# A change to a kernel

A Trainium2 kernel in raw Bass. Each change is traced through the code before it is run; then its result is given, and at the end why.

## The inputs

From the reference program:

~~~python
D_MODEL = 1024
BATCH = 1
SEQ = 4096
DEPTH = 1
DEC_BATCH = 8
DEC_SEQ = 8
PAST_LEN = 1024
PAGE_SIZE = 128
HEAD_DIM = 64
ROT_DIM = HEAD_DIM // 4
ROPE_THETA = 500000.0
EPS = 1e-6
A_HEADS = 6
A_KV_HEADS = 2
DILATED_PATTERNS = ((128, 1), (512, 4), (2048, 16))
WIN_MAX = max(w for w, _ in DILATED_PATTERNS)
B_HEADS = 6
B_KV_HEADS = 2
IDX_HEADS = 8
IDX_DIM = 64
TOPK_MAX = 256
Q_BLOCK = 128
C_HEADS = 4
MEM_LEN = 256
A_Q = A_HEADS * HEAD_DIM
A_KV = A_KV_HEADS * HEAD_DIM
B_Q = B_HEADS * HEAD_DIM
B_KV = B_KV_HEADS * HEAD_DIM
C_Q = C_HEADS * HEAD_DIM
MIX_WIDTH = A_Q + B_Q + C_Q
SPLIT_SIZES = (A_Q, A_KV, A_KV, A_Q, B_Q, B_KV, B_KV, IDX_HEADS * IDX_DIM, IDX_DIM, IDX_HEADS, B_Q, C_Q, C_Q)
SPLIT_POINTS = tuple(int(v) for v in np.cumsum(SPLIT_SIZES)[:-1])
IN_WIDTH = sum(SPLIT_SIZES)
kernel_name = 'hymba_dilated_dsa_memory_step'
_drawn_inputs = setup_inputs
def setup_inputs(seed: int = 0) -> dict:
    key = jax.random.key(seed)
    ks = jax.random.split(key, 20)
    f32 = jnp.float32
    n_pages = PAST_LEN // PAGE_SIZE
    n_phys = (DEC_BATCH * n_pages * 5) // 4
    lw = min(WIN_MAX, PAST_LEN)
    nrm = lambda k, shape, scale=1.0: jax.random.normal(k, shape, f32) * scale
    page_table = jax.random.permutation(ks[10], n_phys)[: DEC_BATCH * n_pages].reshape(DEC_BATCH, n_pages).astype(jnp.int32)
    return {
        'x_prompt': nrm(ks[0], (BATCH, SEQ, D_MODEL)),
        'x_sample': nrm(ks[1], (DEC_BATCH, DEC_SEQ, D_MODEL)),
        'mem_prompt': nrm(ks[2], (BATCH, MEM_LEN, D_MODEL)),
        'cache_win_k': nrm(ks[3], (DEPTH, DEC_BATCH, lw, A_KV_HEADS, HEAD_DIM)),
        'cache_win_v': nrm(ks[4], (DEPTH, DEC_BATCH, lw, A_KV_HEADS, HEAD_DIM)),
        'cache_dsa_k': nrm(ks[5], (DEPTH, n_phys, PAGE_SIZE, B_KV_HEADS, HEAD_DIM)),
        'cache_dsa_v': nrm(ks[6], (DEPTH, n_phys, PAGE_SIZE, B_KV_HEADS, HEAD_DIM)),
        'cache_idx_k': nrm(ks[7], (DEPTH, n_phys, PAGE_SIZE, IDX_DIM)),
        'cache_mem_k': nrm(ks[8], (DEPTH, DEC_BATCH, MEM_LEN, C_HEADS, HEAD_DIM)),
        'cache_mem_v': nrm(ks[9], (DEPTH, DEC_BATCH, MEM_LEN, C_HEADS, HEAD_DIM)),
        'page_table': page_table,
        'g_in': 1.0 + nrm(ks[11], (DEPTH, D_MODEL), 0.01),
        'w_in': nrm(ks[12], (DEPTH, D_MODEL, IN_WIDTH), D_MODEL ** -0.5),
        'w_out': nrm(ks[13], (DEPTH, MIX_WIDTH, D_MODEL), MIX_WIDTH ** -0.5),
        'g_mem': 1.0 + nrm(ks[14], (DEPTH, D_MODEL), 0.01),
        'w_mem_kv': nrm(ks[15], (DEPTH, D_MODEL, 2 * C_Q), D_MODEL ** -0.5),
        'g_final': 1.0 + nrm(ks[16], (D_MODEL,), 0.01),
    }
def setup_inputs(seed=0):
    import zlib
    import numpy as np
    out = dict(_drawn_inputs(seed))
    spreads = {}
    factors = {'g_in': 5.516, 'g_mem': 5.765, 'g_final': 5.715}
    for name, (base, spread) in spreads.items():
        noise = np.random.default_rng([zlib.crc32(name.encode()), seed]).standard_normal(out[name].shape)
        drawn = base * np.exp(spread * noise) if base else spread * noise
        out[name] = __import__('jax').numpy.asarray(drawn.astype(out[name].dtype))
    for name, factor in factors.items():
        out[name] = (out[name] * factor).astype(out[name].dtype)
    return out
~~~

## The kernel

This version passes the check below. Parts that the changes do not touch are left out, as marked.

~~~python
import math
from contextlib import ExitStack
import numpy as np
import concourse.bass as bass
from concourse import mybir
F32 = mybir.dt.float32
BF16 = mybir.dt.bfloat16
U16 = mybir.dt.uint16
I32 = mybir.dt.int32
ALU = mybir.AluOpType
ACT = mybir.ActivationFunctionType
AX = mybir.AxisListType
P = 128
D = 1024
SEQ = 4096
NT = SEQ // P
NSEQ = 8
TDEC = 8
NDEC = NSEQ * TDEC
# ... lines 20 to 22 left out
HD = 64
MEM = 256
EPS = 1e-6
TOPK = 256
KD = D // P
SCALE = HD ** -0.5
IDX_SCALE = HD ** -0.5 * 8 ** -0.5
NEG = -1.0e30
# ... lines 31 to 127 stand in the diff
        def sb(name, shape, dt=F32):
            return ctx.enter_context(nc.sbuf_tensor("t_" + name, shape, dt))
        def sem(name):
            return ctx.enter_context(nc.semaphore("t_" + name))
        w = sb("w", [P, KD, ZW])
        g = sb("g", [P, KD])
        ident = sb("ident", [P, P])
        rope = sb("rope", [P, NT + 1, 2 * ROT])
        x = sb("x", [P, 2, D])
        junk = sb("junk", [P, D])
        ssq, ms, sd, rstd = (sb(n, [P, 2]) for n in ("ssq", "ms", "sd", "rstd"))
        xT = sb("xT", [P, 2, KD, P])
        z = sb("z", [P, 2, ZW])
        turned_a = sb("turned_a", [P, 25, ROT])
        turned_b = sb("turned_b", [P, 25, ROT])
# ... lines 143 to 152 stand in the diff
        x_turned, xT_ready, z_ready, z_out = (sem(n) for n in ("x_turned", "xT_ready", "z_ready", "z_out"))
        rope_step, roped, pairs_packed, z_turned, qT_ready = (
            sem(n) for n in ("rope_step", "roped", "pairs_packed", "z_turned", "qT_ready"))
        gated = sem("gated")
# ... lines 157 to 162 stand in the diff
            both = z[:, p, a:a + 2 * (b - a)].rearrange("q (s r) -> q s r", s=2)[:, :, 0:n * HD]
# ... lines 164 to 173 stand in the diff
                at = bass.ts(t, P)
                zz = z[0:rows, p, :]
                pieces = []
                if sample:
                    pieces += [(outs["win_k_s"], AK, 128), (outs["win_v_s"], AV, 128), (outs["dsa_k_s"], BK, 128),
                               (outs["dsa_v_s"], BV, 128), (outs["idx_k_s"], IK, 64)]
                else:
                    pieces += [(scr["akv"][at, :], AK, 256), (outs["dsa_k"][at, :], BK, 128),
                               (outs["dsa_v"][at, :], BV, 128), (outs["idx_k"][at, :], IK, 64)]
                sp.dma_start(scr["iw"][at, :], z[:, p, IW:IW + 8]).then_inc(z_stored[p], 16)
                for dst, c, n in pieces:
                    sp.dma_start(dst, zz[:, c:c + n]).then_inc(z_stored[p], 16)
                sp.wait_ge(qT_ready, 4 * (2 * u + p + 1))
                sp.dma_start(scr["qkT"][bass.ts(t, P), :], qT[:, p, :]).then_inc(qT_stored[p], 16)
# ... lines 188 to 216 stand in the diff
            sp.wait_ge(z_stored[1], 16 * 8 * NLAST)
        @block.scalar
        def _(act):
            def square(u, p):
                act.wait_ge(x_in[p], 16 * (u + 1))
                act.activation(junk[:, :], x[:, p, :], ACT.Square, accum_out=ssq[:, p:p + 1]).then_inc(squared, 1)
# ... lines 223 to 241 stand in the diff
            def pack(u, p):
                act.wait_ge(roped, 2 * u + p + 1)
                for i, a in ((0, AQ), (3, BQ)):
                    src = z[:, p, a:a + 6 * HD].rearrange("q (s h d) -> q h s d", s=2, h=3)
                    dst = packed[:, p, i:i + 3, :].rearrange("q h (s d) -> q h s d", s=2)
                    act.activation(dst, src, ACT.Copy).then_inc(pairs_packed, 1)
# ... lines 248 to 274 stand in the diff
                dve.wait_ge(squared, 2 * u + p + 1)
                dve.tensor_scalar(ms[:, p:p + 1], ssq[:, p:p + 1], 1.0 / D, EPS, ALU.mult, ALU.add)\
                    .then_inc(mean_done, 1)
# ... lines 278 to 292 stand in the diff
                    n = 16 if pair else 9
                    v = heads(p, AQ, 8, BQ) if pair else heads(p, IQ, 9)
                    ta, tb = turned_a[:, part:part + n, :], turned_b[:, part:part + n, :]
                    if pair:
# ... lines 297 to 306 left out
                    last = dve.tensor_tensor(cut(tb, 8, 16), cut(v, 0, 8), trig(24, 32), ALU.mult)
# ... lines 308 to 312 left out
                dve.tensor_scalar(z[:, p, IW:IW + 8], z[:, p, IW:IW + 8], IDX_SCALE, None, ALU.mult)\
                    .then_inc(roped, 1)
            def qT_out(u, p, start=False):
                for i in range(4):
                    n = 4 if i < 3 else T_N - 12
                    dve.wait_ge(z_turned, 4 * (2 * u + p) + i + 1)
                    if i == 0 and not start:
# ... lines 320 to 352 stand in the diff
                pe.wait_ge(x_in[p], 16 * (u + 1))
                for k in range(KD):
                    if k % 4 == 0 and not start:
                        pe.wait_ge(xT_ready, 2 * (2 * u + p) + k // 4 - 1)
# ... lines 357 to 398 stand in the diff
    def __init__(self, unit, pair, blocks, kind, last):
        self.unit, self.pair, self.blocks, self.kind, self.last = unit, pair, blocks, kind, last
class Unit:
    def __init__(self, kind, which, r, n):
        self.kind, self.which, self.r, self.n = kind, which, r, n
# ... lines 404 to 406 left out
def attend_window(nc, ins, outs, scr):
    units = [Unit("A", which, r, n) for which, d in enumerate(DILATIONS)
             for n in range(SEQ // (P * d)) for r in range(d)]
    units += [Unit("C", 0, 0, t) for t in range(NT)]
    items = [(u, i) for u, U in enumerate(units) for i in range(U.pairs)]
# ... lines 412 to 415 left out
    GROUPS = NT // 8
    FILL = 12
    with ExitStack() as ctx:
        def sb(name, shape, dt=F32):
            return ctx.enter_context(nc.sbuf_tensor("w_" + name, shape, dt))
        def sem(name):
            return ctx.enter_context(nc.semaphore("w_" + name))
        akT, aq, cq = sb("akT", [P, SEQ]), sb("aq", [P, 3, SEQ]), sb("cq", [P, 2, SEQ])
        v = [sb(f"v{d}", [P, NT, P]) for d in DILATIONS]
        ckT, cv = sb("ckT", [P, 2, MEM]), sb("cv", [P, 2, MEM])
        ident, band, none = sb("ident", [P, P]), sb("band", [P, 2 * P]), sb("none", [P, 2 * P])
        S = sb("S", [P, 4, 2, 2 * P])
        PT = sb("PT", [P, 2, 4, P])
        o = sb("o", [P, 3, PW])
        linv = sb("linv", [P, 2, 4])
        SC = [[ctx.enter_context(nc.psum_tensor(f"w_SC{a}{s}", [P, 2 * P], F32)) for s in range(2)]
              for a in range(2)]
        TP = [ctx.enter_context(nc.psum_tensor(f"w_TP{i}", [P, 4, P], F32)) for i in range(2)]
        OP = [ctx.enter_context(nc.psum_tensor(f"w_OP{i}", [P, 8, HD], F32)) for i in range(2)]
        const_in, c_in = sem("const_in"), sem("c_in")
# ... lines 436 to 440 left out
        stored = [sem(f"stored{i}") for i in range(3)]
        block = ctx.enter_context(nc.Block())
        def bank(k, s):
            return SC[k % 2][s][:, :]
        @block.sync
        def _(sp):
            qkT = scr["qkT"]
            sp.dma_start(ident[:, :], ins["ident"]).then_inc(const_in, 16)
            sp.dma_start(band[:, :], ins["band"]).then_inc(const_in, 16)
# ... lines 450 to 466 left out
            sp.dma_start(ckT[:, :, :], scr["mem_kT"].rearrange("p (h n) -> p h n", h=2)).then_inc(c_in, 16)
            sp.dma_start(cv[:, :, :], outs["mem_v"].rearrange("(t p) c -> p t c", p=P)).then_inc(c_in, 16)
# ... lines 469 to 473 left out
        def _(pool):
            pool.memset(none[:, :], 0.0).then_inc(zeroed, 1)
            for u, U in enumerate(units):
                pool.wait_ge(o_out, u + 1)
                if U.kind == "A":
                    d = DILATIONS[U.which]
                    rows = scr["part"][U.which * SEQ:(U.which + 1) * SEQ, :].rearrange("(n p r) c -> n r p c", p=P, r=d)
                    pool.dma_start(rows[U.n, U.r, :, :], o[:, u % 3, :]).then_inc(stored[u % 3], 16)
                else:
                    pool.dma_start(scr["o"][U.n * P:(U.n + 1) * P, 768:1024], o[:, u % 3, 0:4 * HD])\
                        .then_inc(stored[u % 3], 16)
            for i in range(3):
                pool.wait_ge(stored[i], 16 * len(range(i, NU, 3)))
        @block.tensor
        def _(pe):
# ... lines 489 to 516 left out
            def turn(k):
# ... lines 518 to 522 left out
                for b in U.blocks:
                    for s in range(2):
                        mm = pe.transpose(TP[k % 2][:, 2 * b + s, :], S[:, k % 4, s, b * P:(b + 1) * P], ident[:, :])
                mm.then_inc(p_turned, 1)
            def values(k):
# ... lines 528 to 532 left out
                for s in range(2):
                    for b in U.blocks:
# ... lines 535 to 541 left out
                        mm = pe.matmul(OP[u % 2][:, h, :], PT[:, k % 2, 2 * b + s, :], val,
                                       start=(b == U.blocks[0]), stop=(b == 1))
                mm.then_inc(pv_done, 1)
# ... lines 545 to 550 left out
            pe.wait_ge(const_in, 32)
# ... lines 552 to 562 left out
        def _(dve):
            def bias(k):
# ... lines 565 to 567 left out
                if i == 0 and u >= 3:
                    dve.wait_ge(stored[u % 3], 16 * (u // 3))
# ... lines 570 to 598 left out
        def _(act):
# ... lines 600 to 609 left out
            def out(u):
# ... lines 611 to 615 left out
                else:
                    act.wait_ge(inverted, u - (NU - NT) + 1)
                    for h in range(4):
                        mm = act.activation(o[:, u % 3, h * HD:(h + 1) * HD], OP[u % 2][:, h, :], ACT.Copy,
                                            scale=linv[:, u % 2, h:h + 1])
# ... lines 621 to 634 left out
ZS, ZP, ZC, CN, CN_JUNK = 45, 49, 53, 61, 65
# ... lines 636 to 639 left out
def attend_sparse(nc, ins, outs, scr):
# ... lines 641 to 717 left out
    with ExitStack() as ctx:
        def sb(name, shape, dt=F32):
            return ctx.enter_context(nc.sbuf_tensor("p_" + name, shape, dt))
        def sem(name):
            return ctx.enter_context(nc.semaphore("p_" + name))
        ikT, bkT, bv = sb("ikT", [P, SEQ]), sb("bkT", [P, SEQ]), sb("bv", [P, NT, P])
        ident, causal = sb("ident", [P, P]), sb("causal", [P, P])
        iq, iw = sb("iq", [P, 2, 8, P]), sb("iw", [P, 2, 8])
        bq = sb("bq", [P, 2, HEADS, P])
        S = sb("S", [P, 3, SEQ])
# ... lines 728 to 736 left out
        PT = sb("PT", [P, 2, 4, P])
# ... lines 738 to 749 left out
        TP = [ctx.enter_context(nc.psum_tensor(f"p_TP{i}", [P, 4, P], F32)) for i in range(2)]
        OP = [ctx.enter_context(nc.psum_tensor(f"p_OP{i}", [P, 512], F32)) for i in range(2)]
        const_in, cleared, passed = sem("const_in"), sem("cleared"), sem("passed")
# ... lines 753 to 756 left out
        stored = [sem(f"stored{p}") for p in range(2)]
# ... lines 758 to 761 left out
        step, stats, asked, told, picked = (sem(n) for n in ("step", "stats", "asked", "told", "picked"))
        block = ctx.enter_context(nc.Block())
        @block.gpsimd
        def _(pool):
            pool.memset(bq[:, :, :, :], 0.0).then_inc(cleared, 1)
# ... lines 767 to 798 left out
            def store(t):
                sp.wait_ge(o_out, HEADS * (t + 1))
                sp.dma_start(scr["o"][t * P:(t + 1) * P, 384:768], o[:, t % 2, :]).then_inc(stored[t % 2], 16)
# ... lines 802 to 836 left out
            def bank(r):
                if r >= 4:
                    kind, count = ring_users[r - 4]
                    pe.wait_ge({"B": s_biased, "I": relu_done, "U": told}[kind], count)
                return SC[r % 4]
# ... lines 842 to 1218 left out
        def sb(name, shape, dt=F32):
            return ctx.enter_context(nc.sbuf_tensor("d_" + name, shape, dt))
        def sem(name):
            return ctx.enter_context(nc.semaphore("d_" + name))
# ... lines 1223 to 1230 left out
        ident = sb("ident", [P, P])
# ... lines 1232 to 1257 left out
        step, bias_ready, stored = (sem(n) for n in ("step", "bias_ready", "stored"))
        IDX_IN, SMALL_IN = 16 * 13, 16 * 8
        block = ctx.enter_context(nc.Block())
        @block.gpsimd
        def _(pool):
            for tile in (qa, qb):
                pool.memset(tile[:, :, :], 0.0).then_inc(zeroed, 1)
            pool.memset(qc[:, :, :, :], 0.0).then_inc(zeroed, 1)
            pool.memset(vnew[:, :, :, :], 0.0).then_inc(zeroed, 1)
            pool.memset(S[:, :, KEYS:PAST + P], 0.0).then_inc(zeroed, 1)
# ... lines 1268 to 1274 left out
            def store(kind, row, column, head):
                at = {"A": 0, "B": 384, "C": 768}[kind] + head * HD
                sp.dma_start(scr["o"][SEQ:SEQ + R, at:at + HD].rearrange("(n t) d -> t n d", t=TDEC),
                             o[kind][row:row + TDEC, :, column:column + HD]).then_inc(stored, 16)
# ... lines 1279 to 1606 left out
def project_out(nc, ins, outs, scr):
    NLAST = NT // 2
    with ExitStack() as ctx:
        def sb(name, shape, dt=F32):
            return ctx.enter_context(nc.sbuf_tensor("f_" + name, shape, dt))
        def sem(name):
            return ctx.enter_context(nc.semaphore("f_" + name))
        w = sb("w", [P, KD, D])
        gf = sb("gf", [P, D])
        ident = sb("ident", [P, P])
# ... lines 1617 to 1620 left out
        junk = sb("junk", [P, D])
        ssq, ms, sd, rstd = (sb(n, [P, 2]) for n in ("ssq", "ms", "sd", "rstd"))
        tp = [ctx.enter_context(nc.psum_tensor(f"f_tp{i}", [P, 512], F32)) for i in range(2)]
        zp = [ctx.enter_context(nc.psum_tensor(f"f_zp{i}", [P, 512], F32)) for i in range(4)]
        const_in = sem("const_in")
        og_in = [sem(f"og_in{p}") for p in range(2)]
        x_in = [sem(f"x_in{p}") for p in range(2)]
        stored = [sem(f"stored{p}") for p in range(2)]
        shared, weighed, summed = sem("shared"), sem("weighed"), sem("summed")
        mixed, turned, mixT_ready, z_ready, h_ready, norm_act, norm_dve, y_ready = (
            sem(n) for n in ("mixed", "turned", "mixT_ready", "z_ready", "h_ready", "norm_act", "norm_dve",
                             "y_ready"))
        block = ctx.enter_context(nc.Block())
# ... lines 1634 to 1641 left out
        def _(sp):
            def load(u, p, start):
                last = isinstance(u, int) and u == NLAST
                rows, n = (slice(SEQ, SEQ + NDEC), NDEC) if last else (bass.ts(2 * u + p, P), P)
                if not start:
                    sp.wait_ge(turned, 4 * u + 2 * p - 2)
                if last:
                    sp.dma_start(o[0:n, p, :], scr["o"][rows, :]).then_inc(og_in[p], 16)
                else:
                    sp.dma_start(part[:, p, :, :], scr["part"].rearrange("(w t) c -> t w c", w=len(DILATIONS))[rows, :, :])\
                        .then_inc(og_in[p], 16)
                    sp.dma_start(o[:, p, 384:D], scr["o"][rows, 384:D]).then_inc(og_in[p], 16)
                sp.dma_start(gate[0:n, p, :], scr["gate"][rows, :]).then_inc(og_in[p], 16)
                if not start:
                    sp.wait_ge(h_ready, 4 * u + 2 * p - 2)
                src = ins["x_sample"] if last else ins["x_prompt"][rows, :]
                sp.dma_start(x[0:n, p, :], src).then_inc(x_in[p], 16)
# ... lines 1659 to 1669 left out
        def _(pool):
            def store(u, p, start):
                last = isinstance(u, int) and u == NLAST
                pool.wait_ge(y_ready, 2 * u + p + 1)
                if last:
                    pool.dma_start(outs["y_s"], y[0:NDEC, p, :]).then_inc(stored[p], 16)
                else:
                    pool.dma_start(outs["y_p"][bass.ts(2 * u + p, P), :], y[:, p, :]).then_inc(stored[p], 16)
            run(pool, store)
            pool.wait_ge(stored[0], 16 * (NLAST + 1))
            pool.wait_ge(stored[1], 16 * NLAST)
        @block.vector
        def _(dve):
            def combine(u, p):
# ... lines 1684 to 1698 left out
                for d in range(len(DILATIONS)):
                    last = dve.tensor_tensor(out[:, d, :, :], out[:, d, :, :],
# ... lines 1701 to 1714 left out
            def copy(u, p, start):
                for i in range(2):
                    dve.wait_ge(turned, 4 * u + 2 * p + i + 1)
                    if not start and i == 0:
                        dve.wait_ge(z_ready, 4 * u + 2 * p - 2)
                    dve.tensor_copy(mixT[:, p, i * 512:(i + 1) * 512], tp[i][:, :]).then_inc(mixT_ready, 1)
            def residual(u, p, start):
                dve.wait_ge(x_in[p], 16 * (u + 1))
                for i in range(2):
                    dve.wait_ge(z_ready, 4 * u + 2 * p + i + 1)
# ... lines 1725 to 1728 left out
            def norm(u, p):
# ... lines 1730 to 1733 left out
                dve.reciprocal(rstd[:, p:p + 1], sd[:, p:p + 1]).then_inc(norm_dve, 1)
                dve.wait_ge(norm_act, 6 * u + 3 * p + 3)
                dve.tensor_tensor(y[:, p, :], y[:, p, :], gf[:, :], ALU.mult).then_inc(y_ready, 1)
            dve.wait_ge(const_in, 16 * (KD + 2))
# ... lines 1738 to 1767 left out
        def _(act):
            def norm(u, p, start):
                act.wait_ge(h_ready, 4 * u + 2 * p + 2)
                act.activation(junk[:, :], h[:, p, :], ACT.Square, accum_out=ssq[:, p:p + 1]).then_inc(norm_act, 1)
                act.wait_ge(norm_dve, 4 * u + 2 * p + 1)
                act.activation(sd[:, p:p + 1], ms[:, p:p + 1], ACT.Sqrt).then_inc(norm_act, 1)
                if not start:
                    act.wait_ge(stored[p], 16 * u)
                act.wait_ge(norm_dve, 4 * u + 2 * p + 2)
                act.activation(y[:, p, :], h[:, p, :], ACT.Copy, scale=rstd[:, p:p + 1]).then_inc(norm_act, 1)
# ... lines 1778 to 1798 left out
        def _(pe):
            def turn(u, p, start):
                pe.wait_ge(mixed, 2 * u + p + 1)
                for k in range(KD):
                    if k % 4 == 0 and not start:
                        pe.wait_ge(mixT_ready, 4 * u + 2 * p - 1 + k // 4)
                    mm = pe.transpose(tp[k // 4][:, k % 4 * P:(k % 4 + 1) * P], o[:, p, k * P:(k + 1) * P],
                                      ident[:, :])
                    if k % 4 == 3:
                        mm.then_inc(turned, 1)
            def product(u, p, start):
                pe.wait_ge(mixT_ready, 4 * u + 2 * p + 2)
                for i in range(2):
                    if not start:
                        pe.wait_ge(h_ready, 4 * u + 2 * p - 3 + i)
                    for k in range(KD):
                        mm = pe.matmul(zp[2 * p + i][:, :], mixT[:, p, k * P:(k + 1) * P],
                                       w[:, k, i * 512:(i + 1) * 512], start=(k == 0), stop=(k == KD - 1))
                    mm.then_inc(z_ready, 1)
            pe.wait_ge(const_in, 16 * (KD + 2))
# ... lines 1819 to 1837 left out
def shape_tables():
# ... lines 1839 to 1841 left out
    pos = np.concatenate([np.arange(SEQ), PAST + np.arange(NDEC) % TDEC, np.zeros(P - NDEC)]).astype(f)
    ang = pos[:, None] * inv[None, :]
    cos, sin = np.cos(ang).astype(f), np.sin(ang).astype(f)
    rope = np.concatenate([cos, cos, -sin, sin], axis=1).reshape(NT + 1, P, 2 * ROT).transpose(1, 0, 2)
# ... lines 1846 to 1851 left out
    u, t = np.concatenate([by_partition, PAST + np.arange(TDEC)])[None, :], (np.arange(NDEC) % TDEC)[:, None]
    window_s = weight(PAST + t - u)
    row = np.arange(NDEC)
    spread = (row[:, None, None] % TDEC == row % TDEC) & (row // TDEC == np.arange(NSEQ)[:, None])
    spread = np.broadcast_to(spread, (NDEC, NSEQ, NDEC)).reshape(NDEC, -1).astype(f)
    sel = (row[:, None] // TDEC == np.arange(NSEQ))[:, :, None] & (row[:, None] % TDEC == np.arange(48) % TDEC)[:, None, :]
    sel = sel.reshape(NDEC, -1).astype(f)
# ... lines 1859 to 1865 left out
    search = search.reshape(NT, P, 6).transpose(1, 0, 2).astype(f)
# ... lines 1867 to 1870 left out
    causal_s = np.where(np.arange(TDEC)[None, :] <= t, 0.0, NEG).astype(f)
    pow2 = np.tile(2.0 ** -np.arange(SLOW_ROUNDS + 1), (P, 1)).astype(f)
    ranks = np.tile(np.arange(1, 9), (P, 1)).astype(f)
    return {"ident": np.eye(P, dtype=f), "rope": rope, "window_s": window_s, "spread": spread, "sel": sel,
# ... lines 1875 to 1881 stand in the diff
    attend_sampled(nc, ins, outs, scr)
    project_out(nc, ins, outs, scr)
_OUTS = [("y_p", (SEQ, D)), ("y_s", (NDEC, D)),
         ("win_k", (2048, 128)), ("win_v", (2048, 128)), ("win_k_s", (NDEC, 128)), ("win_v_s", (NDEC, 128)),
         ("dsa_k", (SEQ, 128)), ("dsa_v", (SEQ, 128)), ("idx_k", (SEQ, HD)),
         ("dsa_k_s", (NDEC, 128)), ("dsa_v_s", (NDEC, 128)), ("idx_k_s", (NDEC, HD)),
         ("mem_k", (MEM, 256)), ("mem_v", (MEM, 256))]
_SHAPES = [(1, SEQ, D), (NSEQ, TDEC, D), (1, 1, 2048, 2, HD), (1, 1, 2048, 2, HD), (1, NSEQ, TDEC, 2, HD),
# ... lines 1890 to 1892 left out
def kernel(**inputs):
# ... lines 1894 to 1898 left out
    views = {
        "x_prompt": (SEQ, D), "x_sample": (NDEC, D), "mem_prompt": (MEM, D),
# ... lines 1901 to 1903 left out
        "page_table": (1, NSEQ * PAGES), "g_in": (D,), "w_in": (D, ZW), "w_out": (D, D), "g_mem": (D,),
        "w_mem_kv": (D, 512), "g_final": (1, D),
    }
    arrays, ins, outs, scr = {}, {}, {}, {}
    given = {name: _np.asarray(inputs[name]).reshape(shape) for name, shape in views.items()}
    given.update(shape_tables())
    for name, a in given.items():
        a = _np.ascontiguousarray(a)
        arrays[f"in_{name}"] = a
        ins[name] = nc.dram_tensor(f"in_{name}", a.shape, _mybir.dt.from_np(a.dtype), kind="ExternalInput").ap()
    for name, shape in _OUTS:
        outs[name] = nc.dram_tensor(f"out_{name}", shape, F32, kind="ExternalOutput").ap()
    for name, shape in SCRATCH.items():
        scr[name] = nc.dram_tensor(f"scr_{name}", shape, F32, kind="Internal").ap()
# ... lines 1918 to 1921 left out
~~~

## The check

Each version is built for the chip and then run in the instruction-level simulator with its race detector on. The run must end, and the outputs must be finite and agree with the reference within bounds. A version can fail by a data race, a semaphore race, a deadlock, NaN or inf, wrong values, a read of memory that it has not written, or a refusal by the build. The simulator fills memory that was never written with NaN and refuses most reads of bytes that still belong to an earlier tile.

## Change 1, to the kernel above

~~~diff
--- before.py
+++ after.py
@@ -31,97 +31,13 @@
 FAR = -3.0e38
 AQ, AK, AV, AG, BQ, BK, BV, IQ, IK, IW, BG, CQ, CG, ZW = (
     0, 384, 512, 640, 1024, 1408, 1536, 1664, 2176, 2240, 2248, 2632, 2888, 3144)
-ZCHUNKS = [(c, min(512, ZW - c)) for c in range(0, ZW, 512)]
+ZCHUNKS = [(c, min(456, ZW - c)) for c in range(0, ZW, 456)]
 NZ = len(ZCHUNKS)
 T_IQ, T_AQ, T_BQ, T_CQ, T_AK, T_BK, T_IK, T_N = 0, 4, 7, 10, 12, 13, 14, 15
 TW = T_N * P
 ROT = 16
 WINDOW = 2048
 PATTERNS = ((128, 1), (512, 4), (2048, 16))
-def project_memory(nc, ins, outs, scr):
-    with ExitStack() as ctx:
-        def sb(name, shape, dt=F32):
-            return ctx.enter_context(nc.sbuf_tensor("m_" + name, shape, dt))
-        def sem(name):
-            return ctx.enter_context(nc.semaphore("m_" + name))
-        w = sb("w", [P, KD, 512])
-        g = sb("g", [P, KD])
-        ident = sb("ident", [P, P])
-        x = sb("x", [P, 2, D])
-        junk = sb("junk", [P, 2, D])
-        ssq, ms, sd, rstd = (sb(n, [P, 2]) for n in ("ssq", "ms", "sd", "rstd"))
-        xT = sb("xT", [P, 2, KD, P])
-        z = sb("z", [P, 2, 512])
-        mT = sb("mT", [P, 2, 2, P])
-        tr = [ctx.enter_context(nc.psum_tensor(f"m_tr{i}", [P, 4, P], F32)) for i in range(4)]
-        zp = [ctx.enter_context(nc.psum_tensor(f"m_zp{i}", [P, 512], F32)) for i in range(2)]
-        kp = [ctx.enter_context(nc.psum_tensor(f"m_kp{i}", [P, 2, P], F32)) for i in range(2)]
-        loaded, w_scaled, squared, mean_done, rstd_done = (
-            sem(n) for n in ("loaded", "w_scaled", "squared", "mean_done", "rstd_done"))
-        x_turned, xT_ready, z_ready, z_done, k_turned, kT_ready, stored = (
-            sem(n) for n in ("x_turned", "xT_ready", "z_ready", "z_done", "k_turned", "kT_ready", "stored"))
-        block = ctx.enter_context(nc.Block())
-        @block.sync
-        def _(sp):
-            sp.dma_start(x[:, :, :], ins["mem_prompt"].rearrange("(t p) d -> p t d", p=P)).then_inc(loaded, 16)
-            sp.dma_start(ident[:, :], ins["ident"]).then_inc(loaded, 16)
-            sp.dma_start(w[:, :, :], ins["w_mem_kv"].rearrange("(k p) n -> p k n", p=P)).then_inc(loaded, 16)
-            sp.dma_start(g[:, :], ins["g_mem"].rearrange("(k p) -> p k", p=P),
-                         allow_slow_non_contiguous=True).then_inc(loaded, 16)
-            for t in range(2):
-                sp.wait_ge(z_done, t + 1)
-                sp.dma_start(outs["mem_k"][t * P:(t + 1) * P, :], z[:, t, 0:256]).then_inc(stored, 16)
-                sp.dma_start(outs["mem_v"][t * P:(t + 1) * P, :], z[:, t, 256:512]).then_inc(stored, 16)
-            sp.wait_ge(kT_ready, 2)
-            sp.dma_start(scr["mem_kT"], mT[:, :, :, :].rearrange("p h t n -> p (h t n)"))\
-                .then_inc(stored, 16)
-            sp.wait_ge(stored, 5 * 16)
-        @block.scalar
-        def _(act):
-            act.wait_ge(loaded, 64)
-            for t in range(2):
-                act.activation(junk[:, t, :], x[:, t, :], ACT.Square, accum_out=ssq[:, t:t + 1]).then_inc(squared, 1)
-            act.wait_ge(mean_done, 1)
-            act.activation(sd[:, :], ms[:, :], ACT.Sqrt).then_inc(squared, 1)
-            act.wait_ge(rstd_done, 1)
-            for t in range(2):
-                act.wait_ge(z_ready, t + 1)
-                act.activation(z[:, t, :], zp[t][:, :], ACT.Copy, scale=rstd[:, t:t + 1]).then_inc(z_done, 1)
-        @block.vector
-        def _(dve):
-            dve.wait_ge(loaded, 64)
-            for k in range(KD):
-                dve.tensor_scalar(w[:, k, :], w[:, k, :], g[:, k:k + 1], None, ALU.mult).then_inc(w_scaled, 1)
-            dve.wait_ge(squared, 2)
-            dve.tensor_scalar(ms[:, :], ssq[:, :], 1.0 / D, EPS, ALU.mult, ALU.add).then_inc(mean_done, 1)
-            dve.wait_ge(squared, 3)
-            dve.reciprocal(rstd[:, :], sd[:, :]).then_inc(rstd_done, 1)
-            for t in range(2):
-                for h in range(2):
-                    dve.wait_ge(x_turned, 2 * t + h + 1)
-                    dve.tensor_copy(xT[:, t, 4 * h:4 * h + 4, :], tr[2 * t + h][:, :, :]).then_inc(xT_ready, 1)
-            for t in range(2):
-                dve.wait_ge(k_turned, t + 1)
-                dve.tensor_copy(mT[:, :, t, :], kp[t][:, :, :]).then_inc(kT_ready, 1)
-        @block.tensor
-        def _(pe):
-            pe.wait_ge(loaded, 64)
-            for t in range(2):
-                for k in range(KD):
-                    mm = pe.transpose(tr[2 * t + k // 4][:, k % 4, :], x[:, t, k * P:(k + 1) * P], ident[:, :])
-                    if k % 4 == 3:
-                        mm.then_inc(x_turned, 1)
-            pe.wait_ge(w_scaled, KD)
-            for t in range(2):
-                pe.wait_ge(xT_ready, 2 * t + 2)
-                for k in range(KD):
-                    mm = pe.matmul(zp[t][:, :], xT[:, t, k, :], w[:, k, :], start=(k == 0), stop=(k == KD - 1))
-                mm.then_inc(z_ready, 1)
-            for t in range(2):
-                pe.wait_ge(z_done, t + 1)
-                for h in range(2):
-                    mm = pe.transpose(kp[t][:, h, :], z[:, t, h * P:(h + 1) * P], ident[:, :])
-                mm.then_inc(k_turned, 1)
 def project_tokens(nc, ins, outs, scr):
     NLAST = NT // 2
     with ExitStack() as ctx:
@@ -143,10 +59,15 @@
         cs = sb("cs", [P, 2, 2 * ROT])
         packed = sb("packed", [P, 2, 7, P])
         qT = sb("qT", [P, 2, TW])
+        mw, mg = sb("mw", [P, KD, 512]), sb("mg", [P, KD])
+        mz, mT = sb("mz", [P, 2, 512]), sb("mT", [P, 2, 2, P])
         xp = [ctx.enter_context(nc.psum_tensor(f"t_xp{i}", [P, 4, P], F32)) for i in range(2)]
         zp = [ctx.enter_context(nc.psum_tensor(f"t_zp{i}", [P, 512], F32)) for i in range(2)]
         tp = [ctx.enter_context(nc.psum_tensor(f"t_tp{i}", [P, 4, P], F32)) for i in range(2)]
-        const_in, w_in_s = sem("const_in"), sem("w_in")
+        kp = [ctx.enter_context(nc.psum_tensor(f"t_kp{i}", [P, 2, P], F32)) for i in range(2)]
+        const_in, rope_in, w_in_s = sem("const_in"), sem("rope_in"), sem("w_in")
+        mw_in, mw_scaled, k_turned, kT_ready, m_stored = (
+            sem(n) for n in ("mw_in", "mw_scaled", "k_turned", "kT_ready", "m_stored"))
         x_in = [sem(f"x_in{p}") for p in range(2)]
         cs_done, w_scaled, squared, mean_done, root_done, rstd_done = (
             sem(n) for n in ("cs_done", "w_scaled", "squared", "mean_done", "root_done", "rstd_done"))
@@ -157,6 +78,10 @@
         z_stored = [sem(f"z_stored{p}") for p in range(2)]
         qT_stored = [sem(f"qT_stored{p}") for p in range(2)]
         block = ctx.enter_context(nc.Block())
+        def first(u):
+            return isinstance(u, int) and u == 0
+        def products(u, p, c):
+            return 2 * c + p if first(u) else NZ * (2 * u + p) + c
         def heads(p, a, n, b=None):
             if b is None:
                 return z[:, p, a:a + n * HD].rearrange("q (h d) -> q h d", d=HD)[:, :, 0:ROT]
@@ -164,10 +89,13 @@
             return both.rearrange("q s (h d) -> q s h d", d=HD)[:, :, :, 0:ROT]
         @block.sync
         def _(sp):
-            def load(u, p, t, sample=False):
-                src = ins["x_sample"] if sample else ins["x_prompt"][bass.ts(t, P), :]
-                rows = NDEC if sample else P
-                sp.dma_start(x[0:rows, p, :], src).then_inc(x_in[p], 16)
+            def load(p, t):
+                if isinstance(t, str) and t == "sample":
+                    sp.dma_start(x[0:NDEC, p, :], ins["x_sample"]).then_inc(x_in[p], 16)
+                elif isinstance(t, str):
+                    sp.dma_start(x[:, p, :], ins["mem_prompt"][bass.ts(int(t[-1]), P), :]).then_inc(x_in[p], 16)
+                else:
+                    sp.dma_start(x[:, p, :], ins["x_prompt"][bass.ts(t, P), :]).then_inc(x_in[p], 16)
             def store(u, p, t, sample=False):
                 rows = NDEC if sample else P
                 sp.wait_ge(roped, 2 * u + p + 1)
@@ -188,29 +116,45 @@
                 sp.wait_ge(gated, 2 * u + p + 1)
                 for dst, c, n in ((0, AG, 384), (384, BG, 384), (768, CG, 256)):
                     sp.dma_start(scr["gate"][at, dst:dst + n], z[:, p, c:c + n]).then_inc(z_stored[p], 16)
+            def refill(u, p, ahead):
+                sp.wait_ge(x_turned, 4 * u + 2 * p + 2)
+                sp.wait_ge(squared, 2 * u + p + 1)
+                load(p, ahead)
             def step(u, p, t, ahead):
-                if ahead is not None:
-                    sp.wait_ge(x_turned, 4 * u + 2 * p + 2)
-                    sp.wait_ge(squared, 2 * u + p + 1)
-                    load(u, p, ahead, sample=isinstance(ahead, str))
+                refill(u, p, ahead)
                 store(u, p, t)
-            load(0, 0, 0)
-            load(0, 1, 1)
+            load(0, 0)
             sp.dma_start(ident[:, :], ins["ident"]).then_inc(const_in, 16)
             sp.dma_start(g[:, :], ins["g_in"].rearrange("(k p) -> p k", p=P),
                          allow_slow_non_contiguous=True).then_inc(const_in, 16)
-            sp.dma_start(rope[:, :, :], ins["rope"]).then_inc(const_in, 16)
-            for k in range(KD):
-                sp.dma_start(w[:, k, :], ins["w_in"][k * P:(k + 1) * P, :]).then_inc(w_in_s, 16)
-            step(0, 0, 0, 2)
-            step(0, 1, 1, 3)
+            load(1, 1)
+            for a, n in ZCHUNKS:
+                sp.dma_start(w[:, :, a:a + n], ins["w_in"][:, a:a + n].rearrange("(k p) n -> p k n", p=P))\
+                    .then_inc(w_in_s, 16)
+            sp.dma_start(rope[:, :, :], ins["rope"]).then_inc(rope_in, 16)
+            refill(0, 0, 2)
+            refill(0, 1, 3)
+            sp.dma_start(mw[:, :, :], ins["w_mem_kv"].rearrange("(k p) n -> p k n", p=P)).then_inc(mw_in, 16)
+            sp.dma_start(mg[:, :], ins["g_mem"].rearrange("(k p) -> p k", p=P),
+                         allow_slow_non_contiguous=True).then_inc(mw_in, 16)
+            store(0, 0, 0)
+            store(0, 1, 1)
             with sp.Fori(1, NLAST - 1) as u:
                 step(u, 0, 2 * u, 2 * u + 2)
                 step(u, 1, 2 * u + 1, 2 * u + 3)
             u = NLAST - 1
             step(u, 0, 2 * u, "sample")
-            step(u, 1, 2 * u + 1, None)
+            step(u, 1, 2 * u + 1, "memory 0")
+            refill(NLAST, 0, "memory 1")
             store(NLAST, 0, NT, sample=True)
+            for t in range(2):
+                sp.wait_ge(z_out, NZ * (2 * NLAST + 1) + t + 1)
+                sp.dma_start(outs["mem_k"][t * P:(t + 1) * P, :], mz[:, t, 0:256]).then_inc(m_stored, 16)
+                sp.dma_start(outs["mem_v"][t * P:(t + 1) * P, :], mz[:, t, 256:512]).then_inc(m_stored, 16)
+            sp.wait_ge(kT_ready, 2)
+            sp.dma_start(scr["mem_kT"], mT[:, :, :, :].rearrange("p h t n -> p (h t n)"))\
+                .then_inc(m_stored, 16)
+            sp.wait_ge(m_stored, 5 * 16)
             for p in range(2):
                 sp.wait_ge(qT_stored[p], 16 * (NLAST + 1 - p))
             sp.wait_ge(z_stored[0], 16 * (8 * NLAST + 9))
@@ -223,19 +167,19 @@
             def root(u, p):
                 act.wait_ge(mean_done, 2 * u + p + 1)
                 act.activation(sd[:, p:p + 1], ms[:, p:p + 1], ACT.Sqrt).then_inc(root_done, 1)
-            def out_chunks(u, p, lo, hi, start):
+            def out_chunks(u, p, lo, hi):
                 for c in range(lo, hi):
                     a, n = ZCHUNKS[c]
-                    act.wait_ge(z_ready, NZ * (2 * u + p) + c + 1)
-                    if c == lo == 0:
+                    act.wait_ge(z_ready, products(u, p, c) + 1)
+                    if c == 0:
                         act.wait_ge(rstd_done, 2 * u + p + 1)
-                        if not start:
+                        if not first(u):
                             act.wait_ge(z_stored[p], 16 * 8 * u)
                             act.wait_ge(z_turned, 4 * (2 * u + p - 1))
                     act.activation(z[:, p, a:a + n], zp[(NZ * p + c) % 2][:, 0:n], ACT.Copy,
                                    scale=rstd[:, p:p + 1]).then_inc(z_out, 1)
             def silu(u, p):
-                act.wait_ge(z_out, NZ * (2 * u + p + 1))
+                act.wait_ge(z_out, products(u, p, NZ - 1) + 1)
                 for a, n in ((AG, 384), (BG, 384), (CG, 256)):
                     last = act.activation(z[:, p, a:a + n], z[:, p, a:a + n], ACT.Silu)
                 last.then_inc(gated, 1)
@@ -248,27 +192,46 @@
                 for s in range(2):
                     act.activation(packed[:, p, 6, s * HD:(s + 1) * HD], z[:, p, IK:IK + HD], ACT.Copy)\
                         .then_inc(pairs_packed, 1)
-            def step(u, p, start=False, prev=None, ahead=None):
-                if ahead:
-                    square(*ahead)
-                out_chunks(u, p, 0, 2, start)
-                if prev:
-                    pack(*prev)
-                    silu(*prev)
-                out_chunks(u, p, 2, 4, start)
-                if ahead:
-                    root(*ahead)
-                out_chunks(u, p, 4, NZ, start)
+            def step(u, p, prev, ahead):
+                square(*ahead)
+                out_chunks(u, p, 0, 1)
+                pack(*prev)
+                out_chunks(u, p, 1, 2)
+                silu(*prev)
+                out_chunks(u, p, 2, 4)
+                root(*ahead)
+                out_chunks(u, p, 4, NZ)
+            def out_memory(t):
+                act.wait_ge(z_ready, NZ * (2 * NLAST + 1) + t + 1)
+                act.wait_ge(rstd_done, 2 * NLAST + t + 2)
+                act.activation(mz[:, t, :], zp[(t + 1) % 2][:, :], ACT.Copy, scale=rstd[:, 1 - t:2 - t]).then_inc(z_out, 1)
             square(0, 0)
-            root(0, 0)
-            step(0, 0, start=True, ahead=(0, 1))
-            step(0, 1, start=True, prev=(0, 0), ahead=(1, 0))
-            with act.Fori(1, NLAST) as u:
+            act.wait_ge(squared, 1)
+            square(0, 1)
+            for p in range(2):
+                root(0, p)
+            for c in range(NZ):
+                out_chunks(0, 0, c, c + 1)
+                if c == 3:
+                    square(1, 0)
+                if c == 5:
+                    root(1, 0)
+                if c == NZ - 1:
+                    pack(0, 0)
+                    silu(0, 0)
+                out_chunks(0, 1, c, c + 1)
+            step(1, 0, prev=(0, 1), ahead=(1, 1))
+            step(1, 1, prev=(1, 0), ahead=(2, 0))
+            with act.Fori(2, NLAST) as u:
                 step(u, 0, prev=(u - 1, 1), ahead=(u, 1))
                 step(u, 1, prev=(u, 0), ahead=(u + 1, 0))
-            step(NLAST, 0, prev=(NLAST - 1, 1))
+            step(NLAST, 0, prev=(NLAST - 1, 1), ahead=(NLAST, 1))
+            square(NLAST + 1, 0)
             pack(NLAST, 0)
+            root(NLAST + 1, 0)
+            out_memory(0)
             silu(NLAST, 0)
+            out_memory(1)
         @block.vector
         def _(dve):
             def mean(u, p):
@@ -278,15 +241,15 @@
             def recip(u, p):
                 dve.wait_ge(root_done, 2 * u + p + 1)
                 dve.reciprocal(rstd[:, p:p + 1], sd[:, p:p + 1]).then_inc(rstd_done, 1)
-            def x_out(u, p, start=False):
+            def x_out(u, p, start=False, after=None):
                 for h in range(2):
                     dve.wait_ge(x_turned, 2 * (2 * u + p) + h + 1)
                     if h == 0 and not start:
-                        dve.wait_ge(z_ready, NZ * (2 * u + p - 1))
+                        dve.wait_ge(z_ready, after if after else NZ * (2 * u + p - 1))
                     dve.tensor_copy(xT[:, p, 4 * h:4 * h + 4, :], xp[h][:, :, :]).then_inc(xT_ready, 1)
             def rotate(u, p, t):
-                dve.wait_ge(z_out, NZ * (2 * u + p + 1))
-                dve.wait_ge(const_in, 48)
+                dve.wait_ge(z_out, products(u, p, NZ - 1) + 1)
+                dve.wait_ge(rope_in, 16)
                 dve.tensor_copy(cs[:, p, :], rope[:, bass.ds(t, 1), :]).then_inc(cs_done, 1)
                 dve.wait_ge(cs_done, 2 * u + p + 1)
                 for pair, part in ((True, 0), (False, 16)):
@@ -320,33 +283,47 @@
                         dve.wait_ge(qT_stored[p], 16 * u)
                     dve.tensor_copy(qT[:, p, i * 512:i * 512 + n * P],
                                     tp[i % 2][:, 0:n, :].rearrange("q a b -> q (a b)")).then_inc(qT_ready, 1)
-            def step(prev=None, prev_t=None, ahead=None, start=False, x_start=False):
-                if prev:
-                    rotate(*prev, prev_t)
-                if ahead:
-                    mean(*ahead)
-                if prev:
-                    qT_out(*prev, start=start)
-                if ahead:
-                    recip(*ahead)
-                    x_out(*ahead, start=x_start)
-            dve.wait_ge(const_in, 48)
-            mean(0, 0)
-            recip(0, 0)
+            def step(prev, prev_t, ahead, start=False):
+                rotate(*prev, prev_t)
+                mean(*ahead)
+                qT_out(*prev, start=start)
+                recip(*ahead)
+                x_out(*ahead)
+            def scale_w(c):
+                a, n = ZCHUNKS[c]
+                dve.wait_ge(w_in_s, 16 * (c + 1))
+                for k in range(KD):
+                    dve.tensor_scalar(w[:, k, a:a + n], w[:, k, a:a + n], g[:, k:k + 1], None, ALU.mult)\
+                        .then_inc(w_scaled, 1)
             x_out(0, 0, start=True)
-            dve.wait_ge(w_in_s, 16 * KD)
+            dve.wait_ge(const_in, 32)
+            scale_w(0)
+            x_out(0, 1, start=True)
+            for p in range(2):
+                mean(0, p)
+            for p in range(2):
+                recip(0, p)
+            for c in range(1, NZ):
+                scale_w(c)
+            mean(1, 0)
+            recip(1, 0)
+            rotate(0, 0, 0)
+            x_out(1, 0, after=products(0, 0, NZ - 1) + 1)
+            qT_out(0, 0, start=True)
+            step(prev=(0, 1), prev_t=1, ahead=(1, 1), start=True)
+            dve.wait_ge(mw_in, 32)
             for k in range(KD):
-                dve.tensor_scalar(w[:, k, :], w[:, k, :], g[:, k:k + 1], None, ALU.mult).then_inc(w_scaled, 1)
-            step(ahead=(0, 1), x_start=True)
-            step(prev=(0, 0), prev_t=0, ahead=(1, 0), start=True)
-            step(prev=(0, 1), prev_t=1, ahead=(1, 1), start=True)
+                dve.tensor_scalar(mw[:, k, :], mw[:, k, :], mg[:, k:k + 1], None, ALU.mult).then_inc(mw_scaled, 1)
             with dve.Fori(1, NLAST - 1) as u:
                 step(prev=(u, 0), prev_t=2 * u, ahead=(u + 1, 0))
                 step(prev=(u, 1), prev_t=2 * u + 1, ahead=(u + 1, 1))
             u = NLAST - 1
             step(prev=(u, 0), prev_t=2 * u, ahead=(u + 1, 0))
-            step(prev=(u, 1), prev_t=2 * u + 1)
-            step(prev=(NLAST, 0), prev_t=NT)
+            step(prev=(u, 1), prev_t=2 * u + 1, ahead=(u + 1, 1))
+            step(prev=(NLAST, 0), prev_t=NT, ahead=(NLAST + 1, 0))
+            for t in range(2):
+                dve.wait_ge(k_turned, t + 1)
+                dve.tensor_copy(mT[:, :, t, :], kp[t][:, :, :]).then_inc(kT_ready, 1)
         @block.tensor
         def _(pe):
             def turn_x(u, p, start=False):
@@ -357,42 +334,82 @@
                     mm = pe.transpose(xp[k // 4][:, k % 4, :], x[:, p, k * P:(k + 1) * P], ident[:, :])
                     if k % 4 == 3:
                         mm.then_inc(x_turned, 1)
-            def turn_z(u, p, start=False):
-                pe.wait_ge(roped, 2 * u + p + 1)
-                pe.wait_ge(pairs_packed, 4 * (2 * u + p + 1))
+            def turn_z(u, p, lo, hi, start=False):
+                if lo == 0:
+                    pe.wait_ge(roped, 2 * u + p + 1)
+                    pe.wait_ge(pairs_packed, 4 * (2 * u + p + 1))
                 cols = [z[:, p, IQ + P * i:IQ + P * (i + 1)] for i in range(4)]
                 cols += [packed[:, p, i, :] for i in range(6)]
                 cols += [z[:, p, CQ + P * i:CQ + P * (i + 1)] for i in range(2)]
                 cols += [z[:, p, AK:AK + P], z[:, p, BK:BK + P], packed[:, p, 6, :]]
-                for i, c in enumerate(cols):
+                for i, c in list(enumerate(cols))[4 * lo:4 * hi]:
                     if i % 4 == 0 and not (start and i < 8):
                         pe.wait_ge(qT_ready, 4 * (2 * u + p) + i // 4 - 1)
                     mm = pe.transpose(tp[i // 4 % 2][:, i % 4, :], c, ident[:, :])
                     if i % 4 == 3 or i == T_N - 1:
                         mm.then_inc(z_turned, 1)
-            def tile(u, p, prev=None, ahead=None, start=False, prev_start=False):
+            def chunk(u, p, c):
+                a, n = ZCHUNKS[c]
+                i = products(u, p, c)
+                if not (first(u) and c == 0):
+                    pe.wait_ge(z_out, i - 1)
+                bank = zp[p] if first(u) else zp[(NZ * p + c) % 2]
+                for k in range(KD):
+                    mm = pe.matmul(bank[:, 0:n], xT[:, p, k, :], w[:, k, a:a + n], start=(k == 0), stop=(k == KD - 1))
+                mm.then_inc(z_ready, 1)
+            def tile(u, p, prev, ahead):
                 pe.wait_ge(xT_ready, 2 * (2 * u + p) + 2)
-                for c, (a, n) in enumerate(ZCHUNKS):
-                    if c == 2 and prev:
-                        turn_z(*prev, start=prev_start)
-                    if c == 5 and ahead:
+                for c in range(NZ):
+                    if c == 2:
+                        turn_z(*prev, 0, 2)
+                    if c == 3:
+                        turn_z(*prev, 2, 4)
+                    if c == 5:
                         turn_x(*ahead)
-                    if not (start and c < 2):
-                        pe.wait_ge(z_out, NZ * (2 * u + p) + c - 1)
-                    for k in range(KD):
-                        mm = pe.matmul(zp[(NZ * p + c) % 2][:, 0:n], xT[:, p, k, :], w[:, k, a:a + n],
-                                       start=(k == 0), stop=(k == KD - 1))
-                    mm.then_inc(z_ready, 1)
-            pe.wait_ge(const_in, 48)
+                    chunk(u, p, c)
+            def memory(t):
+                pe.wait_ge(xT_ready, 2 * (2 * NLAST + 1 + t) + 2)
+                pe.wait_ge(z_out, NZ * (2 * NLAST + 1) + t - 1)
+                for k in range(KD):
+                    mm = pe.matmul(zp[(t + 1) % 2][:, :], xT[:, 1 - t, k, :], mw[:, k, :], start=(k == 0), stop=(k == KD - 1))
+                mm.then_inc(z_ready, 1)
+            pe.wait_ge(const_in, 32)
             turn_x(0, 0, start=True)
-            pe.wait_ge(w_scaled, KD)
-            tile(0, 0, ahead=(0, 1), start=True)
-            tile(0, 1, prev=(0, 0), ahead=(1, 0), prev_start=True)
-            with pe.Fori(1, NLAST) as u:
+            turn_x(0, 1)
+            for c in range(NZ):
+                pe.wait_ge(w_scaled, KD * (c + 1))
+                for p in range(2):
+                    if c == 0:
+                        pe.wait_ge(xT_ready, 2 * p + 2)
+                    chunk(0, p, c)
+                if c == 4:
+                    turn_x(1, 0)
+            pe.wait_ge(xT_ready, 6)
+            for c in range(NZ):
+                if c == 1:
+                    turn_z(0, 0, 0, 4, start=True)
+                if c == 3:
+                    turn_z(0, 1, 0, 2)
+                if c == 4:
+                    turn_z(0, 1, 2, 4)
+                if c == 5:
+                    turn_x(1, 1)
+                chunk(1, 0, c)
+            tile(1, 1, prev=(1, 0), ahead=(2, 0))
+            with pe.Fori(2, NLAST) as u:
                 tile(u, 0, prev=(u - 1, 1), ahead=(u, 1))
                 tile(u, 1, prev=(u, 0), ahead=(u + 1, 0))
-            tile(NLAST, 0, prev=(NLAST - 1, 1))
-            turn_z(NLAST, 0)
+            tile(NLAST, 0, prev=(NLAST - 1, 1), ahead=(NLAST, 1))
+            pe.wait_ge(mw_scaled, KD)
+            memory(0)
+            turn_x(NLAST + 1, 0)
+            turn_z(NLAST, 0, 0, 4)
+            memory(1)
+            for t in range(2):
+                pe.wait_ge(z_out, NZ * (2 * NLAST + 1) + t + 1)
+                for h in range(2):
+                    mm = pe.transpose(kp[t][:, h, :], mz[:, t, h * P:(h + 1) * P], ident[:, :])
+                mm.then_inc(k_turned, 1)
 DILATIONS = (1, 4, 16)
 PW = 6 * HD + 12
 class Item:
@@ -1875,7 +1892,6 @@
             "causal": causal, "causal_s": causal_s, "pow2": pow2, "ranks": ranks, "band": band,
             "search": search, "signs": signs, "ties": ties}
 def build(nc, ins, outs, scr):
-    project_memory(nc, ins, outs, scr)
     project_tokens(nc, ins, outs, scr)
     attend_window(nc, ins, outs, scr)
     attend_sparse(nc, ins, outs, scr)
~~~

### Trace

**Step 1. Hunks in order.**
- `ZCHUNKS` goes from width 512 to 456.
- `project_memory` is removed. Its work moves into `project_tokens`.
- New SBUF tensors are `mw`, `mg`, `mz` and `mT`. New PSUM tensors are `kp[0..1]`. New semaphores are `rope_in`, `mw_in`, `mw_scaled`, `k_turned`, `kT_ready` and `m_stored`.
- Helpers `first(u)` and `products(u, p, c)` are added.
- SP: `load(p, t)` takes strings, `refill` is split out of `step`, `w` is loaded by column chunk, and the memory loads and stores are added.
- ACT: `out_chunks` waits through `products`; unit 0 interleaves both tiles by chunk; `out_memory` is added.
- DVE: `scale_w(c)` works per chunk, `x_out` gains `after`, and `mw` scaling and `mT` copies are added.
- PE: `turn_z` is split by `lo, hi`, `chunk` picks its bank itself, unit 0 is interleaved, and `memory(t)` and the `kp` transposes are added.
- `build` drops the call to `project_memory`.

**Step 2. Chunk widths.** The starts are 0, 456, 912, 1368, 1824, 2280 and 2736, and the last width is 3144 - 2736 = 408. So NZ = 7, as it was with 512. Each output is at most 456 * 4 = 1824 bytes, inside one 2 KiB bank.

**Step 3. Space.** SBUF bytes per partition:
- `w` 100608, `g` 32, `ident` 512, `rope` 4224, `x` 8192, `junk` 4096, four statistics 32, `xT` 8192.
- `z` 25152, `turned_a` and `turned_b` 3200, `cs` 256, `packed` 7168, `qT` 15360.
- `mw` 16384, `mg` 32, `mz` 4096, `mT` 2048.

The total is 199584, against about 212992 usable. PSUM has two each of `xp`, `zp`, `tp` and `kp`, which fits in eight banks even if each takes a whole one.

**Step 4. Start-up: can anything stall before the first product?** SP loads x tile 0, `ident`, `g` and x tile 1, so `const_in` reaches 32 and PE passes its `wait_ge(const_in, 32)`. `turn_x(0, 0, start=True)` raises `x_turned` to 2. DVE's `x_out(0, 0, start=True)` raises `xT_ready` to 2.

`turn_x(0, 1)` waits for `xT_ready` at 1 and 2, so `xp` is free when it is rewritten. DVE then runs `scale_w(0)`, which needs `w_in_s` at 16 and gives `w_scaled` 8. Could two DMAs in flight on `w_in_s` fill that 16 between them? The Trainium skill's page "DMA: Bandwidth & Descriptors" warns that a wait on a shared semaphore can pass on increments of a later DMA. `wait_ge(w_in_s, 16 * (c + 1))` with seven DMAs queued has this form. The old code waited only for the full total 16 * KD. This is a real suspicion: on chunk 0, the next chunk's early engine completions can help to make 16 while one engine of chunk 0 is still behind. Whether the simulator models that split is not shown, so it is kept as possible.

**Step 5. ACT and DVE statistics for unit 0.** ACT does `square(0, 0)`, waits for `squared` 1, then `square(0, 1)`, so `junk` is not written twice unordered. `mean(0, p)`, `root(0, p)` and `recip(0, p)` wait on 1 and 2 in turn. `out_chunks` waits for `rstd_done` at c == 0. These hold.

**Step 6. Product numbering in unit 0.** `products(0, p, c)` is 2c + p, and PE issues (p, c) as (0,0), (1,0), (0,1), (1,1), (0,2), ..., so the numbers are 0 to 13. Unit 1 starts at 7 * 2 = 14, which continues the count. `chunk` waits `z_out >= i - 1` except at c == 0, which frees the bank two products back, provided ACT reads the bank that PE wrote.

**Step 7. Do the writer and the reader name the same bank?** PE writes:
`bank = zp[p] if first(u) else zp[(NZ * p + c) % 2]`.
ACT reads, in an unchanged line:
`act.activation(z[:, p, a:a + n], zp[(NZ * p + c) % 2][:, 0:n], ACT.Copy, ...)`.

| i | (p, c) | PE writes | ACT reads |
|---|---|---|---|
| 0 | (0,0) | zp[0] | zp[0] |
| 1 | (1,0) | zp[1] | zp[7 % 2] = zp[1] |
| 2 | (0,1) | zp[0] | zp[1] |
| 3 | (1,1) | zp[1] | zp[8 % 2] = zp[0] |
| 4 | (0,2) | zp[0] | zp[0] |

Odd chunks of unit 0 are crossed.

**Step 8. What orders the crossed read at i = 2?** ACT waits `z_ready >= 3`, so product 2 is complete, and then reads zp[1]. PE's product 3 writes zp[1] after `z_out >= 2`, which ACT's copies of products 0 and 1 already satisfied. The only other PE wait near is `w_scaled >= 16`, passed before product 2. So nothing puts product 3's eight matmuls before or after ACT's read of zp[1]. ACT's own increment from that read is `z_out` 3, which PE awaits only at product 4.

The same holds at i = 3: ACT reads zp[0] after `z_ready >= 4`, while PE's product 4 writes zp[0] after `z_out >= 3`, which the copy before it supplied. These are unordered accesses to the same bank and the same bytes. The PSUM page of the Trainium skill says TensorE writing and ScalarE reading one bank and quadrant at once is a collision.

**Step 9. Values, if it ran on.** Product (0,1) would be replaced in `z[:, 0, 456:912]` by zp[1], holding tile 1's columns 0 to 455 or a partial product 3. The values would be finite but wrong for prompt tiles 0 and 1, reaching `idx_k`, `dsa_k` and the rest.

**Step 10. Could a deadlock come first?** At c == 6, ACT's `pack(0, 0)` waits for `roped` 1. DVE's `rotate(0, 0, 0)` needs `z_out` 13, which `out_chunks(0, 0, 6, 7)` has just given, and `rope_in` 16. `root(1, 0)` at c == 5 needs `mean(1, 0)`, which follows all `scale_w` calls and `squared` 3 from ACT at c == 3. `square(1, 0)` needs `refill(0, 0, 2)`, which waits for `x_turned` 2 and `squared` 1. No cycle appears.

**Step 11. Later units and memory, briefly.** From unit 1 both sides use `(NZ * p + c) % 2`. `memory(t)` has number 7 * 33 + t = 231 + t, an odd start, and uses `zp[(t + 1) % 2]` on PE and ACT alike, with wait `z_out >= 231 + t - 1`. Its `rstd` column is 1 - t, matching unit NLAST p = 1 and unit NLAST + 1 p = 0. `x_out(1, 0, after=13)` covers product 12, the last reader of `xT[:, 0]`.

**Step 12. Weighing.** The crossed bank choice in unit 0 is present on every schedule and is met at the third product. It leaves PE's write of zp[1] and ACT's read of zp[1] unordered, so the race detector should stop there before values are compared. The shared `w_in_s` is a lesser, possible fault. The forecast is a data race on `zp`, with wrong values as the alternative should the detector not catch it.

Verdict before the run: it fails with a data race (chance of passing: 3 in 100).

### Result

The version failed with a semaphore race.

~~~text
SemaphoreRace: DVE (I-598) waits for semaphore $102 t_w_in >= 16, which can be met by SP (I-56) (incremented it to 16) and also by SP (I-62) (incremented it to 112): on hardware the wait may pass after either.
~~~

## Trying a fix

Step 4: I-56 and I-62 share $102 t_w_in, so DVE's I-598 wait for 16 identifies no chunk; each chunk needs its own semaphore. Step 7's crossed banks are mended too, and recip(1, 0), which could overwrite rstd before tile 0's last copy, moves behind rotate.

~~~diff
--- before.py
+++ after.py
@@ -66,5 +66,6 @@
         tp = [ctx.enter_context(nc.psum_tensor(f"t_tp{i}", [P, 4, P], F32)) for i in range(2)]
         kp = [ctx.enter_context(nc.psum_tensor(f"t_kp{i}", [P, 2, P], F32)) for i in range(2)]
-        const_in, rope_in, w_in_s = sem("const_in"), sem("rope_in"), sem("w_in")
+        const_in, rope_in = sem("const_in"), sem("rope_in")
+        w_in_s = [sem(f"w_in{c}") for c in range(NZ)]
         mw_in, mw_scaled, k_turned, kT_ready, m_stored = (
             sem(n) for n in ("mw_in", "mw_scaled", "k_turned", "kT_ready", "m_stored"))
@@ -129,7 +130,7 @@
                          allow_slow_non_contiguous=True).then_inc(const_in, 16)
             load(1, 1)
-            for a, n in ZCHUNKS:
+            for c, (a, n) in enumerate(ZCHUNKS):
                 sp.dma_start(w[:, :, a:a + n], ins["w_in"][:, a:a + n].rearrange("(k p) n -> p k n", p=P))\
-                    .then_inc(w_in_s, 16)
+                    .then_inc(w_in_s[c], 16)
             sp.dma_start(rope[:, :, :], ins["rope"]).then_inc(rope_in, 16)
             refill(0, 0, 2)
@@ -177,5 +178,6 @@
                             act.wait_ge(z_stored[p], 16 * 8 * u)
                             act.wait_ge(z_turned, 4 * (2 * u + p - 1))
-                    act.activation(z[:, p, a:a + n], zp[(NZ * p + c) % 2][:, 0:n], ACT.Copy,
+                    bank = zp[p] if first(u) else zp[(NZ * p + c) % 2]
+                    act.activation(z[:, p, a:a + n], bank[:, 0:n], ACT.Copy,
                                    scale=rstd[:, p:p + 1]).then_inc(z_out, 1)
             def silu(u, p):
@@ -292,5 +294,5 @@
             def scale_w(c):
                 a, n = ZCHUNKS[c]
-                dve.wait_ge(w_in_s, 16 * (c + 1))
+                dve.wait_ge(w_in_s[c], 16)
                 for k in range(KD):
                     dve.tensor_scalar(w[:, k, a:a + n], w[:, k, a:a + n], g[:, k:k + 1], None, ALU.mult)\
@@ -307,6 +309,6 @@
                 scale_w(c)
             mean(1, 0)
+            rotate(0, 0, 0)
             recip(1, 0)
-            rotate(0, 0, 0)
             x_out(1, 0, after=products(0, 0, NZ - 1) + 1)
             qT_out(0, 0, start=True)
~~~

Each weight wait now counts one DMA in full. PE and ACT name one bank in unit 0, and rotate's wait for z_out 13 orders tile 0's last scaled copy before recip(1, 0). Six more semaphores are live, and recip now runs later, but ACT needs rstd_done 3 only at unit 1, after roped 1 has released pack(0, 0), so no cycle arises. A further fault in the left-out lines remains possible. Chance of passing: 88 in 100.

The patched version passed the check.

The pass confirms the cure: each chunk's wait now counts its one DMA in full, and the load by chunk stays. The patched version was not run on a chip. The ACT bank line and the move of `recip(1, 0)` behind `rotate` were run only together with it, so neither fault is proven by a run; the move gives up the chance of that small reciprocal running ahead of `rotate`.

## Why change 1 failed

The DMA page of the Trainium skill gives the rule: a DMA's 16 arrives as separate engine completions, so later DMAs in flight can fill part of a threshold and only the full total shows that all data has landed. The passing kernel waited only for `16 * KD`, the full 128 of its eight DMAs. A chip would be harmed too: DVE could scale part of `w` before it lands, and the DMA could leave unscaled weights there (not run).

The trace in hindsight. Step 4 quoted the right wait and the right rule, then left it as possible because "Whether the simulator models that split is not shown". The check lists a semaphore race as a failure of its own, and the seven increments have no wait between them. Step 12 then called it "a lesser, possible fault". The order also favoured it: `scale_w(0)` has to pass this wait before PE's first product, while the crossed bank begins at the third.

The crossed bank of steps 7 and 8 stands in the printed code, but no run shows it alone. In the patched version PE and ACT choose the bank by the same expression.

Step 5 checked `rstd` for unit 0 but not its next writer. `root(1, 0)` comes at c == 5, before `out_chunks(0, 0, 6, 7)`, so by the code `recip(1, 0)` could change `rstd[:, 0:1]` while that copy still needs it. `rotate(0, 0, 0)` waits for `z_out` 13, which orders the two once `recip(1, 0)` follows it.

Step 9 is wrong on `idx_k`: `IK` 2176 to 2240 lies in chunk 4 (1824 to 2280), an even chunk, which is not crossed. `dsa_k`, at 1408 to 1536 in chunk 3, is affected.

To carry over. When one wait for all loads is split into waits per piece, check whether the DMAs in flight still share a semaphore: where a later DMA's increment is ordered neither after the wait nor after the increments that the wait counts, a threshold below their full total is a semaphore race, met as early as the first such wait.
